# Front phase: modulation column sums split in two and placed earlier, DVE work interleaved differently, one weight split moved from GpSimd to VectorE; middle phase: order of w_out and x loads

A Trainium2 kernel in raw Bass, reviewed for correctness before it was run.

## The reference

~~~python
import jax, jax.numpy as jnp
from jax import lax
import numpy as np
D_MODEL = 1024
BATCH = 1
SEQ = 1024
DEPTH = 1
ATT_HEADS = 8
ATT_HEAD_DIM = 64
ATT_WIDTH = ATT_HEADS * ATT_HEAD_DIM
Q_BLOCK = 128
FORGET_BIAS_CENTER = 2.0
GM_GROUPS = 4
GM_GROUP_DIM = 128
GM_WIDTH = GM_GROUPS * GM_GROUP_DIM
GM_CHUNK = 128
PEER_HEADS = 8
PEER_KEY_DIM = 256
PEER_HALF = PEER_KEY_DIM // 2
N_KEYS = 128
N_EXPERTS = N_KEYS * N_KEYS
PEER_TOPK = 16
PEER_TOK_BLOCK = 128
IN_COLS = 3 * ATT_WIDTH + ATT_HEADS + 2 * GM_WIDTH + 2 * D_MODEL
SPLIT_POINTS = (ATT_WIDTH, 2 * ATT_WIDTH, 3 * ATT_WIDTH, 3 * ATT_WIDTH + ATT_HEADS,
                3 * ATT_WIDTH + ATT_HEADS + 2 * GM_WIDTH,
                3 * ATT_WIDTH + ATT_HEADS + 2 * GM_WIDTH + D_MODEL)
EPS = 1e-6
kernel_name = "fox_gmlp_peer_adaln_hybrid"
def rmsnorm(x, g):
    xf = x.astype(jnp.float32)
    y = xf * lax.rsqrt(jnp.mean(xf * xf, axis=-1, keepdims=True) + EPS)
    return (y * g.astype(jnp.float32)).astype(x.dtype)
def layernorm(x, g):
    xf = x.astype(jnp.float32)
    mu = jnp.mean(xf, axis=-1, keepdims=True)
    var = jnp.mean(jnp.square(xf - mu), axis=-1, keepdims=True)
    return ((xf - mu) * lax.rsqrt(var + EPS) * g.astype(jnp.float32)).astype(x.dtype)
def modulate(h, shift, scale):
    return h * (1.0 + scale[:, None, :]) + shift[:, None, :]
def fox_attention(q, k, v, log_f):
    B, S, H, Dh = q.shape
    nb = S // Q_BLOCK
    cum = jnp.cumsum(log_f.astype(jnp.float32), axis=1)
    cum_k = jnp.transpose(cum, (0, 2, 1))
    k_pos = jnp.arange(S)
    q_blocks = q.reshape(B, nb, Q_BLOCK, H, Dh).transpose(1, 0, 2, 3, 4)
    cq_blocks = cum_k.reshape(B, H, nb, Q_BLOCK).transpose(2, 0, 1, 3)
    starts = jnp.arange(nb) * Q_BLOCK
    scale = ATT_HEAD_DIM ** -0.5
    def one_block(args):
        q_blk, cq_blk, start = args
        s = jnp.einsum('bqhd,bkhd->bhqk', q_blk, k).astype(jnp.float32) * scale
        s = s + cq_blk[..., :, None] - cum_k[..., None, :]
        q_pos = start + jnp.arange(Q_BLOCK)
        causal = q_pos[:, None] >= k_pos[None, :]
        s = jnp.where(causal[None, None], s, -jnp.inf)
        p = jax.nn.softmax(s, axis=-1).astype(v.dtype)
        return jnp.einsum('bhqk,bkhd->bqhd', p, v)
    out = lax.map(one_block, (q_blocks, cq_blocks, starts))
    return out.transpose(1, 0, 2, 3, 4).reshape(B, S, H * Dh)
def gmlp_spatial_gating(z, ln_g, w_s, b_s):
    B, S, _ = z.shape
    u, v = jnp.split(z, 2, axis=-1)
    v = layernorm(v, ln_g)
    nc = S // GM_CHUNK
    v = v.reshape(B, nc, GM_CHUNK, GM_GROUPS, GM_GROUP_DIM)
    tril = jnp.tril(jnp.ones((GM_CHUNK, GM_CHUNK), dtype=bool))
    w = jnp.where(tril[None], w_s, jnp.zeros_like(w_s))
    mixed = jnp.einsum('gts,bcsgd->bctgd', w, v) + b_s.T[None, None, :, :, None]
    return u * mixed.reshape(B, S, GM_WIDTH)
def peer(h, w_query, sub_keys, expert_u, expert_v):
    B, S, D = h.shape
    n = B * S
    hf = h.reshape(n, D)
    q = (hf @ w_query).reshape(n, PEER_HEADS, 2, PEER_HALF)
    scores = jnp.einsum('nhpd,hpkd->nhpk', q, sub_keys).astype(jnp.float32)
    s_top, i_top = lax.top_k(scores, PEER_TOPK)
    cand_s = (s_top[:, :, 0, :, None] + s_top[:, :, 1, None, :]).reshape(n, PEER_HEADS, PEER_TOPK * PEER_TOPK)
    cand_i = (i_top[:, :, 0, :, None] * N_KEYS + i_top[:, :, 1, None, :]).reshape(n, PEER_HEADS, PEER_TOPK * PEER_TOPK)
    best_s, best_pos = lax.top_k(cand_s, PEER_TOPK)
    idx = jnp.take_along_axis(cand_i, best_pos, axis=-1)
    gates = jax.nn.softmax(best_s, axis=-1).astype(h.dtype)
    nblk = n // PEER_TOK_BLOCK
    def one_block(args):
        h_blk, idx_blk, g_blk = args
        u = jnp.take(expert_u, idx_blk, axis=0)
        act = jax.nn.gelu(jnp.einsum('thkd,td->thk', u, h_blk))
        vv = jnp.take(expert_v, idx_blk, axis=0)
        return jnp.einsum('thk,thkd->td', g_blk * act, vv)
    out = lax.map(one_block, (hf.reshape(nblk, PEER_TOK_BLOCK, D),
                              idx.reshape(nblk, PEER_TOK_BLOCK, PEER_HEADS, PEER_TOPK),
                              gates.reshape(nblk, PEER_TOK_BLOCK, PEER_HEADS, PEER_TOPK)))
    return out.reshape(B, S, D)
def setup_inputs(seed: int = 0) -> dict:
    key = jax.random.key(seed)
    ks = jax.random.split(key, 20)
    nrm = jax.random.normal
    L, D = DEPTH, D_MODEL
    return {
        "x": nrm(ks[0], (BATCH, SEQ, D), jnp.float32),
        "c": nrm(ks[1], (BATCH, D), jnp.float32),
        "w_mod": nrm(ks[2], (L, D, 6 * D), jnp.float32) * (0.5 * D ** -0.5),
        "b_mod": nrm(ks[3], (L, 6 * D), jnp.float32) * 0.02,
        "norm1_g": 1.0 + 0.05 * nrm(ks[4], (L, D), jnp.float32),
        "w_in": nrm(ks[5], (L, D, IN_COLS), jnp.float32) * D ** -0.5,
        "b_forget": FORGET_BIAS_CENTER + 0.5 * nrm(ks[6], (L, ATT_HEADS), jnp.float32),
        "ln_v_g": 1.0 + 0.05 * nrm(ks[7], (L, GM_WIDTH), jnp.float32),
        "w_spatial": nrm(ks[8], (L, GM_GROUPS, GM_CHUNK, GM_CHUNK), jnp.float32) * GM_CHUNK ** -0.5,
        "b_spatial": 1.0 + 0.1 * nrm(ks[9], (L, GM_GROUPS, GM_CHUNK), jnp.float32),
        "w_branch_a": nrm(ks[10], (L, ATT_WIDTH, D), jnp.float32) * ATT_WIDTH ** -0.5,
        "w_branch_b": nrm(ks[11], (L, GM_WIDTH, D), jnp.float32) * GM_WIDTH ** -0.5,
        "w_out": nrm(ks[12], (L, D, D), jnp.float32) * D ** -0.5,
        "norm2_g": 1.0 + 0.05 * nrm(ks[13], (L, D), jnp.float32),
        "w_query": nrm(ks[14], (L, D, PEER_HEADS * PEER_KEY_DIM), jnp.float32) * D ** -0.5,
        "sub_keys": nrm(ks[15], (L, PEER_HEADS, 2, N_KEYS, PEER_HALF), jnp.float32) * PEER_HALF ** -0.5,
        "expert_u": nrm(ks[16], (L, N_EXPERTS, D), jnp.float32) * D ** -0.5,
        "expert_v": nrm(ks[17], (L, N_EXPERTS, D), jnp.float32) * PEER_HEADS ** -0.5,
        "final_g": 1.0 + 0.05 * nrm(ks[18], (D,), jnp.float32),
    }
def reference(x, c, w_mod, b_mod, norm1_g, w_in, b_forget, ln_v_g, w_spatial, b_spatial,
              w_branch_a, w_branch_b, w_out, norm2_g, w_query, sub_keys, expert_u, expert_v,
              final_g):
    B, S, D = x.shape
    for l in range(DEPTH):
        mod = jax.nn.silu(c) @ w_mod[l] + b_mod[l]
        sh1, sc1, g1, sh2, sc2, g2 = jnp.split(mod, 6, axis=-1)
        h = modulate(rmsnorm(x, norm1_g[l]), sh1, sc1)
        proj = h @ w_in[l]
        q, k, v, f_logit, z, gate_a, gate_b = jnp.split(proj, SPLIT_POINTS, axis=-1)
        log_f = jax.nn.log_sigmoid(f_logit + b_forget[l])
        y_a = fox_attention(q.reshape(B, S, ATT_HEADS, ATT_HEAD_DIM),
                            k.reshape(B, S, ATT_HEADS, ATT_HEAD_DIM),
                            v.reshape(B, S, ATT_HEADS, ATT_HEAD_DIM), log_f)
        y_b = gmlp_spatial_gating(jax.nn.gelu(z), ln_v_g[l], w_spatial[l], b_spatial[l])
        merged = (jax.nn.sigmoid(gate_a) * (y_a @ w_branch_a[l])
                  + jax.nn.sigmoid(gate_b) * (y_b @ w_branch_b[l]))
        x = x + g1[:, None, :] * (merged @ w_out[l])
        h2 = modulate(rmsnorm(x, norm2_g[l]), sh2, sc2)
        x = x + g2[:, None, :] * peer(h2, w_query[l], sub_keys[l], expert_u[l], expert_v[l])
    return rmsnorm(x, final_g)
_drawn_inputs = setup_inputs
def setup_inputs(seed=0):
    import zlib
    import numpy as np
    out = dict(_drawn_inputs(seed))
    spreads = {}
    factors = {'b_mod': 3.358,
     'norm1_g': 4.522,
     'b_forget': 2.716,
     'ln_v_g': 8.0,
     'b_spatial': 4.318,
     'norm2_g': 14.066}
    for name, (base, spread) in spreads.items():
        noise = np.random.default_rng([zlib.crc32(name.encode()), seed]).standard_normal(out[name].shape)
        drawn = base * np.exp(spread * noise) if base else spread * noise
        out[name] = __import__('jax').numpy.asarray(drawn.astype(out[name].dtype))
    for name, factor in factors.items():
        out[name] = (out[name] * factor).astype(out[name].dtype)
    return out
~~~

## The kernel before

This version passed the check below.

Parts that the change does not touch are left out, as marked.

~~~python
from contextlib import ExitStack
import concourse.bass as bass
from concourse import mybir
F32 = mybir.dt.float32
F32R = mybir.dt.float32r
BF16 = mybir.dt.bfloat16
F16 = mybir.dt.float16
U32 = mybir.dt.uint32
ALU = mybir.AluOpType
ACT = mybir.ActivationFunctionType
AX = mybir.AxisListType
P = 128
D = 1024
SEQ = 1024
KD = D // P
TT = SEQ // P
HALF = 512
NH, DH = 8, 64
AW = NH * DH
GG, GD = 4, 128
GW = GG * GD
PH, TOPK, NKEYS = 8, 16, 128
PHALF = 128
NEXP = NKEYS * NKEYS
EPS = 1e-6
CW = 256
COL_K, COL_V, COL_F = AW, 2 * AW, 3 * AW
COL_U = 3 * AW + NH
COL_GV = COL_U + GW
COL_GATE = COL_U + 2 * GW
GATHERED = 3
DENSE = SEQ - GATHERED * P
HD = DENSE // 2
NEG = -1e30
LOWEST = -3.0e38
KB = 1024
BASE = 20992
RETRIEVE = "retrieve"
KEEP = 16512
class Core:
    def __init__(self, nc, ctx):
# ... lines 42 to 44 left out
        self.psum = ctx.enter_context(nc.psum_tensor("psum", [P, 8, HALF], F32))
        self.bank = [self.psum[:, n, :] for n in range(8)]
    def sem(self, name, lasting=False):
        stack, sems = {False: (self.early, self.early_sems), RETRIEVE: (self.second, self.second_sems)}.get(lasting, (None, None))
        s = (stack or self.ctx).enter_context(self.nc.semaphore(name))
# ... lines 50 to 76 left out
    def dram(self, name, shape, dt=F32):
        return self.nc.dram_tensor(name, shape, dt, kind="Internal").ap()
# ... lines 79 to 93 left out
class WeightRing:
# ... lines 95 to 110 left out
    def split_hi(self, nc, act, s, i, unit, parts=1):
        act.wait_ge(self.loaded[s], (i + 1) * 16 * parts)
        act.wait_ge(self.products, unit + 1)
        nc.scalar.activation(self.halves[s].hi[:], self.raw[s][:], ACT.Copy).then_inc(self.hi_done[s], 1)
    def split_lo(self, unit_of, eng, s, i, unit):
        eng.wait_ge(self.hi_done[s], i + 2)
        eng.wait_ge(self.products, unit + 1)
# ... lines 118 to 140 left out
def finish_mod(nc, dve, t, columns, a, b, g, first, end, scale, shift):
    cols = slice(first * KD, end * KD)
    nc.vector.tensor_tensor(t.mod[:, cols], columns, t.b_mod[:, cols], ALU.add)
    dve.drain()
    nc.vector.scalar_tensor_tensor(out=a[:], in0=t.mod[:, scale * KD:(scale + 1) * KD], scalar=1.0, in1=g,
                                   op0=ALU.add, op1=ALU.mult)
    nc.vector.tensor_copy(b[:], t.mod[:, shift * KD:(shift + 1) * KD])
    return dve.drain()
class Norm:
# ... lines 150 to 157 left out
    ACT_TILES, DVE_TILES = ((0, 1, 2), (4, 5)), ((3,), (6, 7))
# ... lines 159 to 183 left out
class Begin:
# ... lines 185 to 195 left out
    def turn(self, pe, n):
# ... lines 197 to 199 left out
        for k in range(4):
            last = self.nc.tensor.transpose(self.core.bank[2 + n % 2][:, k * P:(k + 1) * P], self.sk[:, 4 * n + k, :], self.t.ident[:])
        last.then_inc(self.sk_turned, 1)
    def query(self, pe, j):
# ... lines 204 to 211 left out
    def copy(self, act, n):
        act.wait_ge(self.sk_turned, n + 1)
        self.nc.scalar.activation(self.sk_t[:, 4 * n:4 * n + 4, :].rearrange("d a k -> d (a k)"), self.core.bank[2 + n % 2],
                                  ACT.Copy).then_inc(self.sc_copied, 1)
    def split_lo(self, dve):
        dve.sem_inc(self.ring.lo_done[0], 1)
        self.ring.split_lo(self.nc.vector, dve, 0, 0, 0)
class Middle:
    U = 8
    NC = D // CW
# ... lines 222 to 263 left out
    def load_gates(self, sp, c, b):
# ... lines 265 to 267 left out
        sp.dma_start(self.gate[b][:], self.gates[c * CW + b * P:c * CW + (b + 1) * P]).then_inc(self.gate_in[b], 16)
    def load_out(self, sp, c):
        if c < 2:
            sp.wait_ge(self.hi_done, c + 3)
            sp.wait_ge(self.lo_done, c + 3)
        else:
            sp.wait_ge(self.out_hi, c - 1)
            self.out_lo_ready(sp, c - 2)
        at = self.out_columns(c) * CW
        sp.dma_start(self.raw[c % 2][:], self.w_out[0, :, at:at + CW].rearrange("(k p) n -> p k n", p=P)).then_inc(
            self.out_loaded[c % 2], 16)
    def load_x(self, sp, tile):
        k = tile % 3
        if tile >= 3:
            sp.wait_ge(self.x2_stored[k], tile // 3 * 16)
            sp.wait_ge(self.xn_done, tile - 2)
        sp.dma_start(self.xs[k][:], self.x[tile * P:(tile + 1) * P, :]).then_inc(self.x_in[k], 16)
    def sync(self, sp):
        for c in range(1, self.NC):
            if c >= 2:
                self.load_merge(sp, c)
            for b in range(2):
                self.load_gates(sp, c, b)
        self.load_out(sp, 0)
        self.load_out(sp, 1)
        sp.wait_ge(self.products, self.U * self.NC)
        sp.dma_start(self.g1[:], self.t.gate_rows[0:1, :].to_broadcast([P, D])).then_inc(self.g_in, 16)
        for tile in range(3):
            self.load_x(sp, tile)
        self.load_out(sp, 2)
        self.load_out(sp, 3)
        sp.wait_ge(self.gate_used, 2 * 2 * self.NC)
        self.begin.sync(sp)
        for tile in range(TT):
            k = tile % 3
            sp.wait_ge(self.x2_done, tile + 1)
            sp.dma_start(self.x2_dram[tile * P:(tile + 1) * P, :], self.xs[k][:]).then_inc(self.x2_stored[k], 16)
            if 1 <= tile <= TT - 3:
                self.load_x(sp, tile + 2)
    def sync_end(self, sp):
        for k in range(3):
            sp.wait_ge(self.x2_stored[k], len(range(k, TT, 3)) * 16)
    def split_hi(self, act, c):
        act.wait_ge(self.loaded[c % 2], (c // 2 + 1) * 32)
        if c >= 2:
            act.wait_ge(self.products, self.U * (c - 1))
        k = slice(0, KD if c else 4)
        self.nc.scalar.activation(self.halves[c % 2].hi[:, k], self.raw[c % 2][:, k], ACT.Copy).then_inc(self.hi_done, 1)
    def split_first_hi(self, act, weighed, done):
        act.wait_ge(self.loaded[0], 32)
        act.wait_ge(weighed, done)
        self.nc.scalar.activation(self.first.hi[:], self.raw[0][:, 4:8], ACT.Copy).then_inc(self.first_split, 1)
# ... lines 320 to 323 left out
    def open_gate(self, act, c, b):
        act.wait_ge(self.gate_in[b], (c + 1) * 16)
        self.nc.scalar.activation(self.gate[b][:], self.gate[b][:], ACT.Sigmoid).then_inc(self.gate_open, 1)
    def split_lo(self, eng, unit_of, c):
        eng.wait_ge(self.hi_done, c + 1)
        if c >= 2:
# ... lines 330 to 401 left out
    def vector(self, dve):
# ... lines 403 to 414 left out
        def normed(tile):
# ... lines 416 to 423 left out
            nc.vector.tensor_scalar(self.xn[tile % 2][:], self.xs[tile % 3][:], self.rstd[:, at], None, ALU.mult).then_inc(self.xn_done, 1)
        def halve(tile):
            cols = slice(tile * P, (tile + 1) * P)
            dve.wait_ge(self.affine, tile + 1)
            split(nc, self.h2.hi[:, :, cols], self.h2.lo[:, :, cols], self.tmp[tile % 2][:]).then_inc(self.halved, 1)
        dve.wait_ge(self.g_in, 16)
        for tile in range(TT + 1):
            if tile < TT:
                add_up(tile)
            if tile >= 1 and tile != 1:
                halve(tile - 1)
            if tile < TT:
                normed(tile)
            if tile == 1:
                halve(0)
            if tile == 3:
                dve.drain()
                self.begin.split_lo(dve)
    def merge_ops(self, n):
        c, b, half, side = self.units[n]
# ... lines 444 to 467 left out
    def tensor(self, pe):
# ... lines 469 to 471 left out
        def turn(tile):
# ... lines 473 to 475 left out
            for k in range(KD):
                last = nc.tensor.transpose(self.core.bank[4 + 2 * (tile % 2) + k // 4][:, (k % 4) * P:(k % 4 + 1) * P],
                                           self.xn[tile % 2][:, k * P:(k + 1) * P], self.t.ident[:])
            last.then_inc(self.turned, 1)
        pe.wait_ge(self.gate_used, 2 * 2 * self.NC - 1)
# ... lines 481 to 513 left out
    def gpsimd(self, pool):
        for c in range(2, self.NC):
            self.split_lo(pool, self.nc.gpsimd, c)
        self.split_out_lo(pool, self.nc.gpsimd, 0)
def front(nc, core, t, x, c_in, b_mod, norm1_g, norm2_g, ln_v_g, b_forget, norm, ring, ring_g, w_in, w_mod, w_spatial, b_spatial,
          h, u_t, gv, v, yb_hi, yb_lo, y, middle, retrieve_ahead):
    staged = [core.at(f"pj_staged{k}", 160 + 2 * k, [P, HALF]) for k in range(4)]
    wm = [core.at(f"gm_wm{s}", 168 + 8 * s, [P, KD, CW]) for s in range(2)]
    column_sum = [core.at(f"gm_column_sum{s}", 184 + s, [P, CW]) for s in range(2)]
    tmp = [core.at(f"gm_tmp{k}", 186 + 2 * k, [P, 4, P]) for k in range(2)]
    ws, ws_t = core.at("gm_ws", 186, [P, GG, P]), core.at("gm_ws_t", 190, [P, GG, P])
    bs = core.at("gm_bs", 192, [P, GG, P])
    stats, mv = core.at("gm_stats", 194, [P, TT, 6]), core.at("gm_mv", 194.25, [P, TT, 2])
    root, rstd = core.at("gm_root", 194.375, [P, TT]), core.at("gm_rstd", 194.5, [P, TT])
    z, e = core.at("gm_z", 195, [P, SEQ]), core.at("gm_e", 199, [P, SEQ])
    rows8 = core.at("gm_rows8", 192, [KD, 2, P])
    ones = t.tri[:, P - 1:P]
    rows = core.at("pr_rows", 100, [P, P])
    pr_wm = [core.at(f"pr_wm{g}", kb, [P, KD, HALF]) for g, kb in enumerate((0, 32, 16, 48))]
    pr_sum = core.at("pr_sum", 101, [P, HALF + CW])
    pr_row = core.at("pr_row", 104, [1, HALF])
    wm_first = [core.at(f"gm_wm_first{s}", 80 + 8 * s, [P, KD, CW]) for s in range(2)]
    NSMALL = 4 * KD + 6 * KD + GG - KD
    R_B, R_1, R_2, R_L = KD, 7 * KD, 8 * KD, 9 * KD
    assert NSMALL == R_L + GG
    MOD_COLS = 2 * P
    rows_in, bf_in, consts, cols_ready = core.sem("pr_rows_in"), core.sem("pr_bf_in"), core.sem("pr_consts"), core.sem("pr_cols_ready")
    cols_done, silu_done, idsem, pr_multiplied, pr_summed, a_ready, row_product, row_done = (
        core.sem(f"pr_{n}") for n in ("cols_done", "silu_done", "id", "multiplied", "summed", "a_ready", "row_product", "row_done"))
    x_in, pr_wm_in = core.sems("pr_x_in", 2), core.sems("pr_wm_in", 4)
    norm_units = [(k, half) for part in range(2) for half in range(2) for k in range(part * KD // 2, (part + 1) * KD // 2)]
    staged_r = [core.at(f"pj_staged_r{k}", 160 + 2 * k, [P, HALF], F32R) for k in range(4)]
    stored, qk_hi = core.sems("pj_stored", 4, True), core.sem("pj_qk_hi")
    ws_in, bs_in, wm_in = core.sem("gm_ws_in"), core.sem("gm_bs_in"), core.sems("gm_wm_in", 2)
    turned, var_done, root_done, wt_done, vn_done, mixed, read = (
        core.sem(f"gm_{n}") for n in ("turned", "var_done", "root_done", "wt_done", "vn_done", "mixed", "read"))
    nz_done, ln_done, cum_done, decay_stored, gates_stored = (
        core.sem(f"gm_{n}") for n in ("nz_done", "ln_done", "cum_done", "decay_stored", "gates_stored"))
    multiplied, summed, gates_ready, gates_turned, rows_ready = (
        core.sem(f"gm_{n}") for n in ("multiplied", "summed", "gates_ready", "gates_turned", "rows_ready"))
    groups = [("u", COL_U, 2, 4), ("gv", COL_GV, 2, TT), ("f", COL_F, 1, 2), ("v", COL_V, 2, TT), ("qk", 0, 4, 4)]
    slots = [(kind, col + CW * c, c, per) for kind, col, n, per in groups for c in range(n)]
    first = [sum(slot[3] for slot in slots[:n]) for n in range(len(slots) + 1)]
    at_slot = {kind: [n for n, slot in enumerate(slots) if slot[0] == kind][-1] for kind, _, _, _ in groups}
    GV, F, V, LAST = at_slot["gv"], at_slot["f"], at_slot["v"], len(slots) - 1
    TILES = 4 * D // CW
# ... lines 560 to 563 left out
    QK, QK_USES, GATE_SLOTS = V + 1, 8, 2 * D // P
# ... lines 565 to 580 left out
    UNITS, PAIRS = NH * TT, NH * TT // 2
    AHEAD_GATES = 2
# ... lines 583 to 596 left out
    units = [(g, half) for g in range(GG) for half in range(2)]
    def free_at(n):
        return first[n - 1] + ring.FREE if n else 0
    with nc.Block() as block:
        @block.sync
        def _(sp):
# ... lines 603 to 617 left out
            def load_pieces(g):
                part, which = g // 2, g % 2
                col = which * D + part * HALF
                for kh in range(2):
                    n = 2 * g + kh
                    if n >= 4:
                        sp.wait_ge(pr_wm_in[n - 4], 16)
                    sp.dma_start(pr_wm[g][:, kh * 4:kh * 4 + 4, :], w_mod[0, kh * HALF:(kh + 1) * HALF, col:col + HALF].rearrange(
                        "(k p) n -> p k n", p=P)).then_inc(pr_wm_in[n % 4], 16)
            def load_tokens(half):
# ... lines 628 to 653 left out
            def load_gate(n):
                if n >= 1:
                    sp.wait_ge(ring_g.hi_done[(n - 1) % 2], (n - 1) // 2 + 2)
                    sp.wait_ge(ring_g.lo_done[(n - 1) % 2], (n - 1) // 2 + 2)
                col = COL_GATE + n * P
                sp.dma_start(ring_g.raw[n % 2][:], w_in[0, :, col:col + P].rearrange("(k p) n -> p k n", p=P)).then_inc(
                    ring_g.loaded[n % 2], 16)
            def load_head(hd):
# ... lines 662 to 706 left out
        def _(dve):
# ... lines 708 to 710 left out
            dve.wait_ge(consts, 3)
            nc.vector.tensor_copy(t.ident_bf[:], t.ident[:])
            dve.wait_ge(cols_ready, 1)
            nc.vector.tensor_copy(t.cols[:, 0:NSMALL], core.bank[0][:, 0:NSMALL])
            dve.drain().then_inc(cols_done, 1)
            nc.vector.tensor_copy(t.lnv[:], t.cols[:, R_L:NSMALL])
            dve.wait_ge(silu_done, 1)
            ring.split_lo(nc.vector, dve, 0, 0, 0)
            def mod_columns(g, ks):
                first_col, to = ((0, pr_sum[:, 0:HALF]), (CW, pr_sum[:, HALF:HALF + CW]))[g % 2]
                for k in ks:
                    if k % 4 == 0:
                        n = 2 * g + k // 4
                        dve.wait_ge(pr_wm_in[n % 4], 16 * (n // 4 + 1))
                    src = pr_wm[g][:, k, first_col:HALF]
                    if k == 0:
                        last = nc.vector.tensor_scalar(to, src, t.silu_c[:, 0:1], None, ALU.mult)
                    else:
                        dve.drain()
                        last = nc.vector.scalar_tensor_tensor(out=to, in0=src, scalar=t.silu_c[:, k:k + 1], in1=to,
                                                              op0=ALU.mult, op1=ALU.add)
                if ks[-1] == KD - 1:
                    last.then_inc(pr_multiplied, 1)
            def finish_part(part):
                ks = slice(part * KD // 2, (part + 1) * KD // 2)
                both = lambda v: v.rearrange("p (w k) -> p w k", w=2)
                dve.wait_ge(pr_summed, part + 1)
                nc.vector.tensor_tensor(both(t.mod[:, 0:2 * KD])[:, :, ks], both(core.bank[7][:, MOD_COLS:MOD_COLS + KD]),
                                        both(t.b_mod[:, 0:2 * KD])[:, :, ks], ALU.add)
                dve.drain()
                nc.vector.scalar_tensor_tensor(out=t.a1[:, ks], in0=both(t.mod[:, 0:2 * KD])[:, 1, ks], scalar=1.0, in1=t.norm1_g[:, ks],
                                               op0=ALU.add, op1=ALU.mult)
                nc.vector.tensor_copy(t.b1[:, ks], both(t.mod[:, 0:2 * KD])[:, 0, ks])
                dve.drain().then_inc(a_ready, 1)
            def halve(n):
                k, half = norm_units[n]
                to = slice(half * HALF, (half + 1) * HALF)
                dve.wait_ge(norm.affine, n + 1)
                if n < 4:
                    split(nc, h.hi[:, k, to], h.lo[:, k, to], norm.tmp[n % 4][:]).then_inc(norm.halved, 1)
                else:
                    nc.vector.tensor_tensor(h.lo[:, k, to], norm.tmp[n % 4][:], h.hi[:, k, to].bitcast(F32),
                                            ALU.subtract).then_inc(norm.halved, 1)
            mod_columns(0, range(KD))
            norm.invert(nc, dve, 0)
            mod_columns(1, range(4))
            norm.scale_by_vector(nc, dve, 0)
            mod_columns(1, range(4, KD))
            finish_part(0)
            for n in range(4):
                halve(n)
            mod_columns(2, range(4))
            norm.invert(nc, dve, 1)
            norm.scale_by_vector(nc, dve, 1)
            mod_columns(2, range(4, KD))
            for n in range(4):
                halve(4 + n)
                mod_columns(3, range(2 * n, 2 * n + 2))
            finish_part(1)
            for n in range(8, 16):
                halve(n)
            def mod_tile(m):
                dve.wait_ge(wm_in[m % 2], (m // 2 + 1) * 16)
                if m >= 2:
                    dve.wait_ge(summed, m - 1)
                to, src = column_sum[m % 2][:], wm_first[m] if m < 2 else wm[m % 2]
                nc.vector.tensor_scalar(to, src[:, 0, :], t.silu_c[:, 0:1], None, ALU.mult)
                for k in range(1, KD):
                    dve.drain()
                    last = nc.vector.scalar_tensor_tensor(out=to, in0=src[:, k, :], scalar=t.silu_c[:, k:k + 1], in1=to,
                                                          op0=ALU.mult, op1=ALU.add)
                last.then_inc(multiplied, 1)
            def variances():
                dve.wait_ge(ring.evicted, first[GV + 1] + ring.FREE)
                for c in range(TT):
                    nc.vector.bn_stats(stats[:, c, :], gv[:, c, :])
                dve.drain()
                for c in range(TT):
                    nc.vector.bn_aggr(mv[:, c, :], stats[:, c, :])
                dve.drain()
# ... lines 791 to 804 left out
            def decays():
# ... lines 806 to 808 left out
                dve.drain()
                nc.vector.tensor_tensor_scan(e[0:NH, :], ones[0:NH, :].to_broadcast([NH, SEQ]), z[0:NH, :], 0.0,
                                             ALU.mult, ALU.add)
                dve.drain()
# ... lines 813 to 836 left out
            for n in range(len(slots)):
                if n >= 2:
                    ring.split_lo(nc.vector, dve, n % 2, n // 2, free_at(n))
                if n == GV + 2:
                    variances()
# ... lines 842 to 854 left out
            def split_gate(n):
                if n == 0:
                    dve.wait_ge(ring.products, ring.produced(first[LAST] - 1))
                ring_g.split_lo(nc.vector, dve, n % 2, n // 2, 2 * n - 1 if n >= 2 else 0)
            split_gate(0)
            for k in (6, 7):
# ... lines 861 to 940 left out
            middle.weigh(dve, 0)
            middle.split_lo(dve, nc.vector, 0)
            fold(PAIRS - 2)
            lower_y(2)
# ... lines 945 to 949 left out
            middle.weigh(dve, 2)
            middle.weigh(dve, 3)
            middle.split_lo(dve, nc.vector, 1)
            middle.vector(dve)
        @block.tensor
        def _(pe):
            pe.sem_inc(ring.products, ring.FREE + 1)
            pe.sem_inc(ring_g.products, ring_g.FREE + 1)
            pe.wait_ge(rows_in, 5 * 16)
            pe.wait_ge(consts, 3)
            nc.tensor.transpose(core.bank[0][:, 0:NSMALL], rows[0:NSMALL, :], t.ident[0:NSMALL, 0:NSMALL]).then_inc(cols_ready, 1)
            pe.wait_ge(silu_done, 1)
            def row_products(g, kh):
                n = 2 * g + kh
                pe.wait_ge(pr_wm_in[n % 4], 16 * (n // 4 + 1))
                for k in range(kh * 4, kh * 4 + 4):
                    last = nc.tensor.matmul(core.bank[7][0:1, 0:CW], t.silu_c[:, k:k + 1], pr_wm[g][:, k, 0:CW],
                                            start=k == 0, stop=k == KD - 1)
                if kh == 1:
                    last.then_inc(row_product, 1)
            def mod_sums(part):
                to = core.bank[7][:, MOD_COLS:MOD_COLS + KD]
                pe.wait_ge(row_done, part + 1)
                for b in range(2):
                    at = part * CW + b * P
                    nc.tensor.transpose(to[:, 4 + b:5 + b], pr_row[0:1, at:at + P], t.ident[0:1, 0:1])
                pe.wait_ge(pr_multiplied, 2 * part + 2)
                for b, col in enumerate((0, 1, 2, 3, 6, 7)):
                    last = nc.tensor.matmul(to[:, col:col + 1], pr_sum[:, b * P:(b + 1) * P], ones, start=True, stop=True)
                last.then_inc(pr_summed, 1)
            def turn(n):
                k, half = norm_units[n]
                norm.scaled(pe, half)
                if n >= 3:
                    pe.wait_ge(norm.affine, n - 2)
                for tt in range(4):
                    last = nc.tensor.transpose(core.bank[4 + n % 3][:, tt * P:(tt + 1) * P],
                                               norm.xn[:, half * 4 + tt, k * P:(k + 1) * P], t.ident[:])
                last.then_inc(norm.turned, 1)
            def first_slot(n):
                k, half = norm_units[n]
                tokens = slice(half * HALF, (half + 1) * HALF)
                if k == 0:
                    pe.wait_ge(ring.evicted, 2 * half + 2)
                pe.wait_ge(norm.halved, n + 1)
                for nb in range(2):
                    for i, (w, v) in enumerate(passes(ring.halves[0], h)):
                        last = nc.tensor.matmul(core.bank[2 * half + nb], w[:, k, nb * P:(nb + 1) * P], v[:, k, tokens],
                                                start=k == 0 and i == 0, stop=k == KD - 1 and i == 2)
                    if k == KD - 1:
                        last.then_inc(ring.products, 1)
            row_products(1, 0)
            row_products(1, 1)
            turn(0)
            turn(1)
            mod_sums(0)
            turn(2)
            ring.ready(pe, 0, 0)
            for n in range(4):
                if n == 0:
                    turn(3)
                first_slot(n)
            row_products(3, 0)
            for n in (4, 5, 6):
                turn(n)
            row_products(3, 1)
            turn(7)
            for n in (4, 5, 6):
                first_slot(n)
                turn(n + 4)
            mod_sums(1)
            first_slot(7)
            for n in range(8, 16):
                if n + 3 < 16:
                    turn(n + 3)
                first_slot(n)
            def column_sums(m):
                pe.wait_ge(multiplied, m + 1)
                for b in range(CW // P):
                    at = m * CW // P + b
                    last = nc.tensor.matmul(core.bank[7][:, at:at + 1], column_sum[m % 2][:, b * P:(b + 1) * P], ones,
                                            start=True, stop=True)
                last.then_inc(summed, 1)
            def mix(n):
                g, half = units[n]
                if n >= 3:
                    pe.wait_ge(read, n - 2)
                for c in range(4):
                    last = nc.tensor.matmul(core.bank[4 + n % 3][:, c * P:(c + 1) * P],
                                            gv[:, half * 4 + c, g * GD:(g + 1) * GD], ws_t[:, g, :], start=True, stop=True)
                last.then_inc(mixed, 1)
            for n, (kind, col, c, per) in enumerate(slots):
                if n == 0:
                    continue
# ... lines 1044 to 1055 left out
                if n == 1:
                    pe.wait_ge(ws_in, 16)
                    for g in range(GG):
                        last = nc.tensor.transpose(core.bank[4][:, g * P:(g + 1) * P], ws[:, g, :], t.ident[:])
                    last.then_inc(turned, 1)
                for m in sums_after[n]:
# ... lines 1062 to 1098 left out
            def turn_weights(m, r):
# ... lines 1100 to 1109 left out
                for at, u, kt in blocks:
                    last = nc.tensor.transpose(core.bank[4 + c % 2][:, at * P:(at + 1) * P],
                                               prob[u % 4][:, kt * P:(kt + 1) * P], t.ident[:])
                last.then_inc(turned_p, 1)
            def weigh(m, r):
# ... lines 1115 to 1133 left out
            for g, part in enumerate((2, 5)):
                last = nc.tensor.transpose(core.bank[4][0:KD, g * P:(g + 1) * P],
                                           t.mod[:, part * KD:(part + 1) * KD], t.ident[:])
            last.then_inc(gates_turned, 1)
            gate(pe, gate_ops(0))
# ... lines 1139 to 1141 left out
            FILL = {4: (3, 3, 3, 3, 3, 3, 3, 3), 3: (4, 4, 4, 4, 4, 4), 2: (6, 6, 6, 6), 1: (10, 14)}
# ... lines 1143 to 1174 left out
        def _(act):
# ... lines 1176 to 1182 left out
            nc.scalar.activation(t.silu_c[:], t.cols[:, 0:KD], ACT.Silu).then_inc(silu_done, 1)
            nc.scalar.activation(norm.root[:, 0:1], ones, ACT.Sqrt)
            ring.split_hi(nc, act, 0, 0, 0)
            def squares(n):
# ... lines 1187 to 1189 left out
            def copy_row(part):
                act.wait_ge(row_product, part + 1)
                nc.scalar.activation(pr_row[0:1, part * CW:(part + 1) * CW], core.bank[7][0:1, 0:CW], ACT.Copy)
                act.drain().then_inc(row_done, 1)
            def affine(n):
# ... lines 1195 to 1223 left out
            affine(7)
            ring.split_hi(nc, act, 1, 0, free_at(1))
            act.wait_ge(a_ready, 2)
            for n in range(8, 16):
                affine(n)
            act.wait_ge(bf_in, 16)
            for n, (kind, col, c, per) in enumerate(slots):
                if 0 < n < LAST:
                    ring.split_hi(nc, act, (n + 1) % 2, (n + 1) // 2, free_at(n + 1))
                elif n == LAST:
                    act.wait_ge(ring.products, ring.produced(first[LAST] - 1))
# ... lines 1235 to 1340 left out
            copy_rest(PAIRS - 1)
            for n in range(5, 8):
                raise_y(n)
            middle.open_gate(act, 0, 1)
            middle.split_hi(act, 1)
            middle.scalar(act)
        @block.gpsimd
        def _(pool):
            nc.gpsimd.memset(t.ident[:], 0.0).then_inc(idsem, 1)
            nc.gpsimd.memset(t.mask[:], 0.0).then_inc(idsem, 1)
            nc.gpsimd.memset(t.tri[:], 1.0).then_inc(idsem, 1)
            nc.gpsimd.iota(t.iota16[:], pattern=[[1, TOPK]], base=0, channel_multiplier=0,
                           allow_small_or_imprecise_dtypes=True)
            pool.wait_ge(idsem, 3)
            nc.gpsimd.affine_select(out=t.ident[:], in_=t.ident[:], compare_op=ALU.not_equal, fill=1.0, base=0,
                                    pattern=[[-1, P]], channel_multiplier=1).then_inc(consts, 1)
            nc.gpsimd.affine_select(out=t.mask[:], in_=t.mask[:], compare_op=ALU.is_ge, fill=NEG, base=0,
                                    pattern=[[-1, P]], channel_multiplier=1).then_inc(consts, 1)
            nc.gpsimd.affine_select(out=t.tri[:], in_=t.tri[:], compare_op=ALU.is_ge, fill=0.0, base=0,
                                    pattern=[[1, P]], channel_multiplier=-1).then_inc(consts, 1)
            ring.split_lo(nc.gpsimd, pool, 1, 0, free_at(1))
            for use in range(2 * QK_USES):
                c, j = use // 4, use % 4
                rows_at = slice(c * CW + (j % 2) * P, c * CW + (j % 2 + 1) * P)
                pool.wait_ge(qk_hi, use + 1)
                pool.dma_start(t.qk_dram[0, rows_at, (j // 2) * HALF:(j // 2 + 1) * HALF], staged_r[use % 2][:].bitcast(F32)).then_inc(stored[use % 2], 16)
                pool.wait_ge(ring.evicted, first[QK + c] + j + 1 + ring.FREE)
                pool.dma_start(t.qk_dram[1, rows_at, (j // 2) * HALF:(j // 2 + 1) * HALF],
                               staged_r[2 + use % 2][:].bitcast(F32)).then_inc(stored[2 + use % 2], 16)
            for r in range(2 * GATE_SLOTS):
                pool.wait_ge(ring_g.evicted, r + 1 + ring_g.FREE)
                pool.dma_start(t.gate_dram[(r // 2) * P:(r // 2 + 1) * P, (r % 2) * HALF:(r % 2 + 1) * HALF],
                               staged[r % 2][:]).then_inc(stored[r % 2], 16)
            middle.gpsimd(pool)
class Ahead:
    FIRST, IN_HEADS, IN_TAIL = 2, 6, 3
    HEADS = IN_HEADS + IN_TAIL
    EVERY = NKEYS // 8
    EXTRA = 5
    BLOCKS = EVERY + EXTRA
    def __init__(self, nc, core, t, expert_u, expert_u_t, h):
# ... lines 1382 to 1423 left out
    def turn(self, pe, n, m, pair):
        pe.wait_ge(self.un_in[m], pair * 16 + 16)
        for q in range(2):
            pe.wait_ge(self.lo_out, (n - self.HEADS) * 2 + (q + 1))
            for k in range(4):
                kb = 4 * q + k
                last = self.nc.tensor.matmul(self.turn_bank[q][:, k * P:(k + 1) * P], self.un[m][:, kb * P:(kb + 1) * P], self.t.ident[:],
                                             start=k == 0, stop=k == 3, is_transpose=True, skip_group_check=True)
            last.then_inc(self.turned, 1)
# ... lines 1433 to 1471 left out
def retrieve(nc, core, t, ring, begin, w_query, h, pick_i, pick_j, gate, ahead, h_rows):
# ... lines 1473 to 1476 left out
    NSUM, ROUND = TOPK + 7 * 8 + 8, 1.5 * 2.0 ** 23
# ... lines 1478 to 1492 left out
    HB = P // 2
# ... lines 1494 to 1498 left out
    U = 4
    JOBS, FIRST_JOB = ahead.IN_HEADS, ahead.FIRST
    with nc.Block() as block:
# ... lines 1502 to 1521 left out
        def _(pool):
            pool.sem_inc(ring.lo_done[1], 1)
            ring.split_lo(nc.gpsimd, pool, 1, 0, U)
            def decode(h, s):
                pl, (a, b) = place[:].rearrange("p t k -> p (t k)"), (ab[s][:, 0, :], ab[s][:, 1, :])
# ... lines 1527 to 1553 left out
                if h + 3 < PH:
                    ring.split_lo(nc.gpsimd, pool, (h + 3) % 2, (h + 3) // 2, (h + 3) * U)
                ahead.lower_columns(pool, nc.gpsimd, h + 1, (h + 1) % 2)
                for p in range(2):
                    hot4 = hot[p].rearrange("p (t k) a -> p t k a", t=TT)
                    pool.wait_ge(hot_done, h * 2 + (p + 1))
                    nc.gpsimd.tensor_tensor(hot4, hot4, top_f[s][:, :, p, :].unsqueeze(2).to_broadcast([P, TT, TOPK, TOPK]),
                                            ALU.mult).then_inc(picked, 1)
            ring.split_lo(nc.gpsimd, pool, 0, 1, 2 * U)
            ahead.lower_columns(pool, nc.gpsimd, 0, 0)
            for d in range(PH - 1):
# ... lines 1565 to 1568 left out
        def _(pe):
# ... lines 1570 to 1596 left out
            def rows_by_token(n):
# ... lines 1598 to 1602 left out
                for k in range(4):
                    for a, part in enumerate((h.lo, h.hi)):
                        last = nc.tensor.matmul(core.bank[4 + n % 2][:, k * P:(k + 1) * P],
                                                part[:, k0 + k, tile * P:(tile + 1) * P].bitcast(F32), t.ident[:], start=a == 0, stop=a == 1)
                last.then_inc(h_turned, 1)
            for k in range(ahead.IN_TAIL):
# ... lines 1609 to 1614 left out
        def _(act):
# ... lines 1616 to 1662 left out
            chunk(0)
            nc.scalar.activation(t.minus[:], t.ident[:], ACT.Copy, scale=-1.0)
            chunk(1)
            for h in range(PH - 2):
# ... lines 1667 to 1683 left out
        def _(dve):
# ... lines 1685 to 1784 left out
            LAST = PH - 1
# ... lines 1786 to 1796 left out
class Scatter:
    G = 16
    def __init__(self, nc, core, t, ahead):
        self.nc, self.core, self.t, self.ahead = nc, core, t, ahead
        G, B = self.G, t.WB
# ... lines 1802 to 1816 left out
    GATE_SCALE = 2.0 ** 15
    def prepare(self, pick_i, pick_j, gate, g_row, g_gate):
# ... lines 1819 to 1821 left out
        with nc.Block() as block:
# ... lines 1823 to 1829 left out
            def _(pe):
                for a, src in enumerate((pick_i, pick_j, gate)):
                    for half in range(2):
                        for k in range(4):
                            last = nc.tensor.transpose(core.bank[2 * a + half][:, k * P:(k + 1) * P], src[:, half * 4 + k, :], t.ident[:])
                    last.then_inc(turned, 1)
            @block.scalar
# ... lines 1837 to 1948 left out
def experts(nc, core, t, expert_u, expert_u_t, expert_v, h, h_rows, acc, g_row, g_gate, ahead, scatter, end):
    PRIME = 24
    NSTEP = NKEYS // 2
    NB = DENSE // t.WB
    NKEPT = 4
    KEPT = NKEPT // 2
    NU = DENSE // P - KEPT
    PERIOD = 4
    PER = 4 * PERIOD - 2
    ROWS = 2 * GATHERED
    SLOTS = 2 * ROWS
# ... lines 1960 to 1969 left out
    FIRST_TURN = scatter.GROUPS - scatter.NG
    FIRST_PARTS = ((1, 2), (3, 4), (5, 6, 7), (8, 9), (10, 11), (12, 13), (14, 15, 16), (17, 18), (19, 20), (21, 22), (23, 24, 25), (26, 27))
    PEELED = len(FIRST_PARTS) // PERIOD
# ... lines 1973 to 1987 left out
    LATE = NSTEP // PERIOD - 1 - ahead.EXTRA
    LATE_BEFORE = {2: 8, 3: 12, 4: 14, 5: 18, 6: 20}
# ... lines 1990 to 2017 left out
    ORDER = (("share", 0), ("kept", 0), ("share", 1), ("kept", 1), ("share", 2))
# ... lines 2019 to 2043 left out
    NI = NSTEP // PERIOD - 1
    ALL_HIDDEN = NI * PER - 2 * ahead.EXTRA + PER + PRIME
# ... lines 2046 to 2049 left out
    with nc.Block() as block:
# ... lines 2051 to 2084 left out
        def _(pool):
            u_all, v_all = expert_u[0], expert_v[0]
            def gather(all_rows, to, s, col, done):
                nc.gpsimd.indirect_dma_start(to[:], None, all_rows, bass.IndirectOffsetOnAxis(row[s][:, col:col + 1], 0)).then_inc(done, 16)
            def refill(c, s, slot, all_rows, to, col, done):
                pool.wait_ge(row_used, c * SLOTS + slot)
                if slot == 1:
                    pool.wait_ge(indexed, c + 2)
                pool.sem_inc(carried, 1)
                gather(all_rows, to[col % 3], s, col, done[col % 3])
            def rows(c, s, last=False):
                for k in range(3):
# ... lines 2097 to 2116 left out
        def _(pe):
# ... lines 2118 to 2182 left out
            LATEST = {0: ("hide", 2, -1), 1: ("share", -1, 1), 2: ("share", -1, 2), 3: ("share", -1, 2)}
# ... lines 2184 to 2462 left out
class Finish:
    ORDER = (5, 6, 7, 2, 3, 4, 0, 1)
    LOADS = (0, 2, 3, 5, 6, 8)
    ADDS = {2: (0,), 3: (1,), 4: (2,)}
# ... lines 2467 to 2530 left out
def decoder_layer(nc, x, c, w_mod, b_mod, norm1_g, w_in, b_forget, ln_v_g, w_spatial, b_spatial, w_branch_a, w_branch_b,
          w_out, norm2_g, w_query, sub_keys, expert_u, expert_v, final_g, expert_u_t, out):
    with ExitStack() as ctx:
        core = Core(nc, ctx)
        t = core
        t.ident, t.ident_bf = core.keep("ident", [P, P]), core.keep("ident_bf", [P, P], BF16)
        t.mask, t.tri = core.keep("mask", [P, P], BF16), core.keep("tri", [P, P])
        t.minus = core.keep("minus", [P, P], F32R)
# ... lines 2539 to 2541 left out
        t.lnv = core.keep("lnv", [P, GG])
        t.silu_c, t.mod = core.keep("silu_c", [P, KD]), core.keep("mod", [P, 6 * KD])
        t.b_mod, t.norm1_g, t.norm2_g = t.cols[:, KD:7 * KD], t.cols[:, 7 * KD:8 * KD], t.cols[:, 8 * KD:9 * KD]
        t.gate_rows = core.dram("gate_rows", [2, D])
# ... lines 2546 to 2585 left out
_INS = ["x", "c", "w_mod", "b_mod", "norm1_g", "w_in", "b_forget", "ln_v_g", "w_spatial", "b_spatial", "w_branch_a",
        "w_branch_b", "w_out", "norm2_g", "w_query", "sub_keys", "expert_u", "expert_v", "final_g"]
def kernel(**inputs):
# ... lines 2589 to 2593 left out
    for name in _INS:
        a = np.ascontiguousarray(inputs[name])
        arrays[f"in_{name}"] = a
        args[name] = nc.dram_tensor(f"in_{name}", a.shape, mybir.dt.from_np(a.dtype), kind="ExternalInput").ap()
    columns = np.asarray(inputs["expert_u"])[0].reshape(NKEYS // 2, 2, NKEYS, KD, P).transpose(0, 4, 1, 3, 2)
    arrays["in_expert_u_t"] = np.ascontiguousarray(columns).reshape(NKEYS // 2, P, 2, D)
    args["expert_u_t"] = nc.dram_tensor("in_expert_u_t", (NKEYS // 2, P, 2, D), F32, kind="ExternalInput").ap()
    out = nc.dram_tensor("out_dram", (1, SEQ, D), F32, kind="ExternalOutput").ap()
# ... lines 2602 to 2605 left out
~~~

## The change

The change aims to shorten the critical path at the start of the layer. The modulation sums are split into `shift_sums` and `scale_sums`, so that PE can reduce the shift columns as soon as DVE has produced them, with part 0 placed in bank 3 because the row product is still accumulating in bank 7. DVE interleaves `mod_columns` more finely with `halve` and takes over the low split of the second weight slot from GpSimd. In the middle phase the third `w_out` block is requested before the wait on the merge products, and the fourth before x tiles 1 and 2.

~~~diff
--- before.py
+++ after.py
@@ -289,14 +289,15 @@
             for b in range(2):
                 self.load_gates(sp, c, b)
         self.load_out(sp, 0)
         self.load_out(sp, 1)
+        self.load_out(sp, 2)
         sp.wait_ge(self.products, self.U * self.NC)
         sp.dma_start(self.g1[:], self.t.gate_rows[0:1, :].to_broadcast([P, D])).then_inc(self.g_in, 16)
-        for tile in range(3):
-            self.load_x(sp, tile)
-        self.load_out(sp, 2)
+        self.load_x(sp, 0)
         self.load_out(sp, 3)
+        self.load_x(sp, 1)
+        self.load_x(sp, 2)
         sp.wait_ge(self.gate_used, 2 * 2 * self.NC)
         self.begin.sync(sp)
         for tile in range(TT):
             k = tile % 3
@@ -535,9 +536,10 @@
     wm_first = [core.at(f"gm_wm_first{s}", 80 + 8 * s, [P, KD, CW]) for s in range(2)]
     NSMALL = 4 * KD + 6 * KD + GG - KD
     R_B, R_1, R_2, R_L = KD, 7 * KD, 8 * KD, 9 * KD
     assert NSMALL == R_L + GG
-    MOD_COLS = 2 * P
+    def mod_at(part):
+        return (core.bank[3][:, 0:KD], core.bank[7][:, CW:CW + KD])[part]
     rows_in, bf_in, consts, cols_ready = core.sem("pr_rows_in"), core.sem("pr_bf_in"), core.sem("pr_consts"), core.sem("pr_cols_ready")
     cols_done, silu_done, idsem, pr_multiplied, pr_summed, a_ready, row_product, row_done = (
         core.sem(f"pr_{n}") for n in ("cols_done", "silu_done", "id", "multiplied", "summed", "a_ready", "row_product", "row_done"))
     x_in, pr_wm_in = core.sems("pr_x_in", 2), core.sems("pr_wm_in", 4)
@@ -734,9 +736,9 @@
             def finish_part(part):
                 ks = slice(part * KD // 2, (part + 1) * KD // 2)
                 both = lambda v: v.rearrange("p (w k) -> p w k", w=2)
                 dve.wait_ge(pr_summed, part + 1)
-                nc.vector.tensor_tensor(both(t.mod[:, 0:2 * KD])[:, :, ks], both(core.bank[7][:, MOD_COLS:MOD_COLS + KD]),
+                nc.vector.tensor_tensor(both(t.mod[:, 0:2 * KD])[:, :, ks], both(mod_at(part)),
                                         both(t.b_mod[:, 0:2 * KD])[:, :, ks], ALU.add)
                 dve.drain()
                 nc.vector.scalar_tensor_tensor(out=t.a1[:, ks], in0=both(t.mod[:, 0:2 * KD])[:, 1, ks], scalar=1.0, in1=t.norm1_g[:, ks],
                                                op0=ALU.add, op1=ALU.mult)
@@ -756,19 +758,30 @@
             mod_columns(1, range(4))
             norm.scale_by_vector(nc, dve, 0)
             mod_columns(1, range(4, KD))
             finish_part(0)
-            for n in range(4):
-                halve(n)
-            mod_columns(2, range(4))
+            halve(0)
+            halve(1)
+            mod_columns(2, range(0, 1))
+            halve(2)
+            mod_columns(2, range(1, 2))
+            halve(3)
+            mod_columns(2, range(2, 3))
             norm.invert(nc, dve, 1)
             norm.scale_by_vector(nc, dve, 1)
-            mod_columns(2, range(4, KD))
-            for n in range(4):
-                halve(4 + n)
-                mod_columns(3, range(2 * n, 2 * n + 2))
+            mod_columns(2, range(3, KD))
+            halve(4)
+            mod_columns(3, range(0, 3))
+            halve(5)
+            mod_columns(3, range(3, 6))
+            halve(6)
+            mod_columns(3, range(6, KD))
+            halve(7)
             finish_part(1)
-            for n in range(8, 16):
+            for n in range(8, 12):
+                halve(n)
+            ring.split_lo(nc.vector, dve, 1, 0, free_at(1))
+            for n in range(12, 16):
                 halve(n)
             def mod_tile(m):
                 dve.wait_ge(wm_in[m % 2], (m // 2 + 1) * 16)
                 if m >= 2:
@@ -966,17 +979,20 @@
                     last = nc.tensor.matmul(core.bank[7][0:1, 0:CW], t.silu_c[:, k:k + 1], pr_wm[g][:, k, 0:CW],
                                             start=k == 0, stop=k == KD - 1)
                 if kh == 1:
                     last.then_inc(row_product, 1)
-            def mod_sums(part):
-                to = core.bank[7][:, MOD_COLS:MOD_COLS + KD]
+            def shift_sums(part):
+                pe.wait_ge(pr_multiplied, 2 * part + 1)
+                for b in range(4):
+                    nc.tensor.matmul(mod_at(part)[:, b:b + 1], pr_sum[:, b * P:(b + 1) * P], ones, start=True, stop=True)
+            def scale_sums(part):
                 pe.wait_ge(row_done, part + 1)
                 for b in range(2):
                     at = part * CW + b * P
-                    nc.tensor.transpose(to[:, 4 + b:5 + b], pr_row[0:1, at:at + P], t.ident[0:1, 0:1])
+                    nc.tensor.transpose(mod_at(part)[:, 4 + b:5 + b], pr_row[0:1, at:at + P], t.ident[0:1, 0:1])
                 pe.wait_ge(pr_multiplied, 2 * part + 2)
-                for b, col in enumerate((0, 1, 2, 3, 6, 7)):
-                    last = nc.tensor.matmul(to[:, col:col + 1], pr_sum[:, b * P:(b + 1) * P], ones, start=True, stop=True)
+                for b in range(2):
+                    last = nc.tensor.matmul(mod_at(part)[:, 6 + b:7 + b], pr_sum[:, HALF + b * P:HALF + (b + 1) * P], ones, start=True, stop=True)
                 last.then_inc(pr_summed, 1)
             def turn(n):
                 k, half = norm_units[n]
                 norm.scaled(pe, half)
@@ -998,12 +1014,13 @@
                                                 start=k == 0 and i == 0, stop=k == KD - 1 and i == 2)
                     if k == KD - 1:
                         last.then_inc(ring.products, 1)
             row_products(1, 0)
+            shift_sums(0)
             row_products(1, 1)
             turn(0)
+            scale_sums(0)
             turn(1)
-            mod_sums(0)
             turn(2)
             ring.ready(pe, 0, 0)
             for n in range(4):
                 if n == 0:
@@ -1013,12 +1030,13 @@
             for n in (4, 5, 6):
                 turn(n)
             row_products(3, 1)
             turn(7)
+            shift_sums(1)
             for n in (4, 5, 6):
                 first_slot(n)
                 turn(n + 4)
-            mod_sums(1)
+            scale_sums(1)
             first_slot(7)
             for n in range(8, 16):
                 if n + 3 < 16:
                     turn(n + 3)
@@ -1357,9 +1375,8 @@
             nc.gpsimd.affine_select(out=t.mask[:], in_=t.mask[:], compare_op=ALU.is_ge, fill=NEG, base=0,
                                     pattern=[[-1, P]], channel_multiplier=1).then_inc(consts, 1)
             nc.gpsimd.affine_select(out=t.tri[:], in_=t.tri[:], compare_op=ALU.is_ge, fill=0.0, base=0,
                                     pattern=[[1, P]], channel_multiplier=-1).then_inc(consts, 1)
-            ring.split_lo(nc.gpsimd, pool, 1, 0, free_at(1))
             for use in range(2 * QK_USES):
                 c, j = use // 4, use % 4
                 rows_at = slice(c * CW + (j % 2) * P, c * CW + (j % 2 + 1) * P)
                 pool.wait_ge(qk_hi, use + 1)
~~~

## The check

The check is the build for the chip, then a run in the instruction-level simulator with its race detector on. The run must end, and the outputs must be finite and agree with the reference within bounds. The ways it can end:

A. it passes
B. a data race: two accesses to the same memory (SBUF, PSUM or DRAM) that nothing orders, a PSUM bank conflict among them
C. a semaphore race: a wait that different increments can meet, or an increment or clear that is not ordered with a wait and can change what the wait sees
D. deadlock or hang: instructions wait on each other for ever, whether the build finds the cycle, the simulator stops, or the run times out
E. NaN or inf turns up in an output or on the way
F. wrong values: finite, but they differ from the reference by more than the check allows
G. a read of memory that was never written or still holds another tile's data, or an access out of bounds
H. the build refuses the kernel: no space, an operand or instruction that the hardware rules do not allow, or a check of the builder such as low-precision accumulation
I. the chip stops the program with an error

## The review, before the run

**Bank 7, part 1 (least trusted).** The old `mod_sums` began with `pe.wait_ge(row_done, part + 1)`. No write to the sum columns could therefore start before ACT's `copy_row` had finished reading `core.bank[7][0:1, 0:CW]`.

The new `shift_sums(1)` waits only on `pr_multiplied >= 3`. It then writes `core.bank[7][:, CW:CW + KD]` on all 128 partitions. The `row_done` wait has moved into `scale_sums`, which runs later.

The bytes are disjoint: columns 256–259 are written and 0–255 are read. The bank and quadrant 0 are the same, though, and the Trainium skill's PSUM page counts a TensorE write against a ScalarE read there as a collision, even at disjoint columns.

Three things could still order the two accesses:
- `pr_multiplied = 3` comes from `mod_columns(2, range(3, KD))` on DVE. That precedes `halve(4)` and has no link to `copy_row(1)`.
- `turn(7)`, just before it on PE, waits `norm.affine >= 5`, so only affines 0–4 are known to be done.
- ACT order would therefore have to place `copy_row(1)` before `affine(4)`.

The ACT sequence is partly hidden, but `affine(7)` stands alone at its end. PE runs `turn(4..6)`, `row_products(3, 1)`, `turn(7)`. The mirrored ACT order is affine 4–6, `copy_row(1)`, `affine(7)`, and in that order nothing orders the read against the write.

**Bank 3, part 0.** Bank 3 avoids clearing bank 7's written-bits between `row_products(1, 0)` and `(1, 1)`. Its next writer is `first_slot(4)`, behind `norm.halved >= 5`. DVE raises that after `finish_part(0)` has read the bank and drained, so this is ordered. A hidden ACT scratch use of bank 3 is possible but has no sign in the code.

**pr_sum.**
- Shift reads 0:512 after `pr_multiplied` 1 or 3; scale reads 512:768 after 2 or 4.
- Columns 6 and 7 still take `HALF + b * P`, as before.
- `mod_columns(2)` and `(3)` overwrite only after `finish_part(0)` waited `pr_summed >= 1`.

**DVE pieces.** Ranges 0, 1, 2, 3–7 and 0–2, 3–5, 6–7 each cover eight k once. The k = 0 and k = 4 load waits remain, and only the piece ending at 7 increments. Every k > 0 drains first.

**PE against DVE, part 1.** `scale_sums(1)` needs `pr_multiplied` 4, which DVE issues after `halve(6)` and before `halve(7)`. PE reaches it after `first_slot(6)` and `turn(10)`. No cycle.

**split_lo on DVE.** It waits `hi_done[1] >= 2` and products `FREE + 1`. ACT splits slot 1 right after `affine(7)`, ahead of `affine(8)`, so `halve(8)` already implies it. PE needs slot 1 only after `first_slot(15)`. The pool code shows no initial `lo_done[1]` increment, so removing its split drops only the one that DVE now makes.

**Middle loads.**
- `load_out(2)` still waits `out_hi >= 1` and `out_lo_ready(sp, 0)`, which protect `raw[0]`. Its producers are ACT and GpSimd; neither should need `g1` or x for block 0.
- `load_out(3)` waits on block 1's splits, which should not need x tiles 1 and 2; `g1` and x0 are requested first.
- All x loads still follow the products wait, so reuse of `xs` space is no earlier than before.

**Accumulation and numerics.** The sums are single start/stop matmuls, and no accumulation group is open in their bank when they run. All eight columns are written before `finish_part`. Arithmetic is unchanged.

If `copy_row(1)` does precede `affine(4)`, or if disjoint columns of one bank are not reported, the version passes. Values would come out right either way in a simulator that ignores collisions.

Chances: A 28%, B 60%, C 2%, D 5%, E 1%, F 2%, G 1%, H 1%, I 0%.

Forecast: B

## The result

The version failed with a data race.

~~~text
PsumBankConflict: PSUM bank conflict (core 0): Activation READ(psum) and the earlier PE WRITE(psum) both use PSUM bank 7, partitions 0-31, and nothing orders them: the earlier instruction is PE instruction #85 and engine Activation is only synchronized with PE instructions through #77. Two engines may not access one 2048-byte PSUM bank within the same 32-partition quadrant at the same time, reads included and whether or not their bytes overlap (here partitions 0-127 on PE and 0-0 on Activation): the bank is one single-ported RAM per partition and the hardware does not arbitrate. On trn2 the NEFF runs to completion and NRT reports TRAINIUM_NC_ERROR_TYPE_PSUM_COLLISION (NRT_EXEC_COMPLETED_WITH_ERR, code 1004), a colliding read can return corrupted data and a colliding Activation or DVE write is mostly dropped; measured for every pairing of a PE write, an Activation read or write and a DVE read or write in one block, clean across quadrants and across banks. Order the two with a semaphore wait, or put them on different banks. (neuron-cc's scheduler fences such pairs, in a pass concourse does not run; Tile serializes the accesses to each PSUM bank.)
Prior Instruction I-2604 :  PE Matmult out=[dt.float32@psum_set+3843:[[4096, 128], [1, 1]]] in=[dt.float32@tri_52_set+127:[[128, 128], [1, 1]], dt.float32@pr_sum_164_set+384:[[768, 128], [1, 128]]] start_tensor_calc=True stop_tensor_calc=True tile_size=(128, 128) tile_position=(0, 0) 
Current Instruction I-7387 : ACT Activation wait:S[pr_row_product]>=2 out=[dt.float32@pr_row_165_set+256:[[512, 1], [1, 256]]] in=[dt.float32@psum_set+3584:[[4096, 1], [1, 256]], 0, 1, 0] func=ActivationFunctionType.Copy 
~~~

## The repair

A later version passed the same check. Against the failing version:

~~~diff
--- before.py
+++ after.py
@@ -978,23 +978,24 @@
                 for k in range(kh * 4, kh * 4 + 4):
                     last = nc.tensor.matmul(core.bank[7][0:1, 0:CW], t.silu_c[:, k:k + 1], pr_wm[g][:, k, 0:CW],
                                             start=k == 0, stop=k == KD - 1)
                 if kh == 1:
                     last.then_inc(row_product, 1)
             def shift_sums(part):
                 pe.wait_ge(pr_multiplied, 2 * part + 1)
                 for b in range(4):
                     nc.tensor.matmul(mod_at(part)[:, b:b + 1], pr_sum[:, b * P:(b + 1) * P], ones, start=True, stop=True)
-            def scale_sums(part):
+            def turn_row(part):
                 pe.wait_ge(row_done, part + 1)
                 for b in range(2):
                     at = part * CW + b * P
                     nc.tensor.transpose(mod_at(part)[:, 4 + b:5 + b], pr_row[0:1, at:at + P], t.ident[0:1, 0:1])
+            def scale_sums(part):
                 pe.wait_ge(pr_multiplied, 2 * part + 2)
                 for b in range(2):
                     last = nc.tensor.matmul(mod_at(part)[:, 6 + b:7 + b], pr_sum[:, HALF + b * P:HALF + (b + 1) * P], ones, start=True, stop=True)
                 last.then_inc(pr_summed, 1)
             def turn(n):
                 k, half = norm_units[n]
                 norm.scaled(pe, half)
                 if n >= 3:
                     pe.wait_ge(norm.affine, n - 2)
@@ -1012,34 +1013,37 @@
                     for i, (w, v) in enumerate(passes(ring.halves[0], h)):
                         last = nc.tensor.matmul(core.bank[2 * half + nb], w[:, k, nb * P:(nb + 1) * P], v[:, k, tokens],
                                                 start=k == 0 and i == 0, stop=k == KD - 1 and i == 2)
                     if k == KD - 1:
                         last.then_inc(ring.products, 1)
             row_products(1, 0)
             shift_sums(0)
             row_products(1, 1)
             turn(0)
+            turn_row(0)
             scale_sums(0)
             turn(1)
             turn(2)
             ring.ready(pe, 0, 0)
             for n in range(4):
                 if n == 0:
                     turn(3)
                 first_slot(n)
             row_products(3, 0)
             for n in (4, 5, 6):
                 turn(n)
             row_products(3, 1)
             turn(7)
-            shift_sums(1)
             for n in (4, 5, 6):
                 first_slot(n)
+                if n == 5:
+                    turn_row(1)
+                    shift_sums(1)
                 turn(n + 4)
             scale_sums(1)
             first_slot(7)
             for n in range(8, 16):
                 if n + 3 < 16:
                     turn(n + 3)
                 first_slot(n)
             def column_sums(m):
                 pe.wait_ge(multiplied, m + 1)
~~~

## Which parts matter

Each of these was run through the same check:

- only the part of the repair at lines 992 to 992 (from `pe.wait_ge(pr_multiplied, 2 * part + 2)`) of the failing version: read memory that it had not written, or went out of bounds ("RuntimeError: Attempt to read data for psum tensor psum (id: 1) accessed memory that's partially uninitialized")
- the repair without its part at lines 1021 to 1021 (from `scale_sums(0)`) of the failing version: read memory that it had not written, or went out of bounds ("RuntimeError: Attempt to read data for psum tensor psum (id: 1) accessed memory that's partially uninitialized")
- the repair without its part at lines 1034 to 1037 (from `shift_sums(1)`) of the failing version: failed with a data race, as before

## Why

The fault is where `shift_sums(1)` stands on PE, together with the wait it no longer has. The old `mod_sums` began with `pe.wait_ge(row_done, part + 1)`. Every write to the sum columns therefore came after ACT's `copy_row` had read the row product out of bank 7 and drained. The change moved that wait into `scale_sums`, and `shift_sums` waits only on `pr_multiplied`.

For part 1, `mod_at(1)` is `core.bank[7][:, CW:CW + KD]`, which is in the bank that `copy_row(1)` reads.

The message decodes to exactly these two instructions:
- `psum_set+3843` is 7·512 + 256 + 3, and `pr_sum_164_set+384` is 3·128. The write is therefore the matmul with b = 3 of `shift_sums(1)`.
- The read starts at 3584 = 7·512 and covers 256 columns of one partition. It writes `pr_row` from 256 and waits `pr_row_product` >= 2, so it is `copy_row(1)`.

Counting transposes and matmuls on PE confirms the numbers.
- 1 first transpose, `row_products(1, 0)` 4, `shift_sums(0)` 4, `row_products(1, 1)` 4, `turn(0)` 4, `scale_sums(0)` 4, `turn(1)` and `turn(2)` 8: 29.
- `turn(3)` 4 and four `first_slot` calls of 6 (two `nb`, three passes): 57.
- `row_products(3, 0)` 4, `turn(4)` to `turn(6)` 12, `row_products(3, 1)` 4: 77.
- `turn(7)` is #78–81 and `shift_sums(1)` is #82–85.

So #77 is the matmul that raises `row_product` to 2, and ACT knows nothing later of PE. PE runs on through `turn(7)` into #82–85 without waiting for `copy_row(1)`. Columns 256–259 and 0–255 are disjoint, but bank and quadrant 0 are shared, and that is what the rule counts.

Part 0 has no such conflict because its sums are in bank 3 while `copy_row(0)` reads bank 7.

The repair splits `scale_sums`. `turn_row` takes the `row_done` wait and the two transposes. `turn_row(1)` then stands directly before `shift_sums(1)`, after `first_slot(5)`. ACT raises `row_done` from `act.drain()` after the copy, so the matmuls can start only after the read has finished. This is a real ordering, not a silenced check.

The runs agree. Without the part at 1034 to 1037, `shift_sums(1)` stays after `turn(7)` and the race returns.

The other two runs show what an incomplete split does. With the 992 part alone, a second `def scale_sums` replaces the first, and the transposes are never issued. Without the 1021 part, `turn_row(0)` is never called. Either way columns 4 and 5 of the sums are not written for part 0, and a read of partly unwritten PSUM fails. That read comes before `shift_sums(1)` can start, so these two runs say nothing about the race. The split lets `row_done` be awaited before the shift matmuls while `pr_multiplied` 2·part + 2 is awaited later.

The rest of the change (bank 3, the DVE interleaving, the moved `split_lo`, the w_out and x loads) stands in the version that passed.

The smallest repair suggested by the code is `pe.wait_ge(row_done, 2)` before `shift_sums(1)` at its old place; not run. It is also not settled whether moving `shift_sums(1)` past `first_slot(5)` without the wait would do. That hangs on where `copy_row(1)` stands in the ACT order that is left out; not run.

## On a chip

Yes, if the two overlap in time: the Trainium skill's PSUM page reports that a TensorE write and a ScalarE read in one bank and quadrant raise the collision error, even at disjoint columns, and that the reader mostly gets wrong data. Here that could corrupt `pr_row`, from which two of the part 1 scale columns are made. How often the two would overlap on a chip is not shown.

## The review in hindsight

The forecast, the place and the mechanism were right. The deciding step was to ask what the old `pe.wait_ge(row_done, part + 1)` had protected, then to test each remaining wait as a substitute: `pr_multiplied` comes from DVE and has no link to `copy_row(1)`, and `turn(7)` proves only affines 0–4.

It also treated "The bytes are disjoint" as no defence and went by bank and quadrant, which is the rule the tool applied.

The guess that ACT runs affine 4–6, `copy_row(1)`, `affine(7)` fits the message. ACT was synchronized only through #77, the last matmul of `row_products(3, 1)`, and not through `turn(7)`, which ends at #81. The exact ACT order remains hidden.

The places it called safe (bank 3 for part 0, the DVE pieces, the moved `split_lo`, the middle loads) are all in the version that passed.

## What to carry to other kernels

When a routine is split so that part of it can run earlier, list what each wait at its head protected, and check that every piece still has that protection. A wait that guards a data input may also be the only thing that keeps a write out of a PSUM bank that another engine is reading. Compare the PSUM accesses of two engines by bank and 32-partition quadrant, not by columns, and make sure the writer waits on a signal raised when the read has completed.
